# A change to a kernel

A Trainium2 kernel in raw Bass. Each change is traced through the code before it is run; then its result is given, and at the end why.

## The inputs

From the reference program:

~~~python
D_MODEL = 2048
BATCH = 1
SEQ = 256
DEPTH = 1
HG_HEADS = 8
HG_KDIM = 128
HG_VDIM = 128
HG_QF = HG_HEADS * HG_KDIM
HG_WIDTH = HG_HEADS * HG_VDIM
HG_CHUNK = 64
AT_HEADS = 16
AT_KV_HEADS = 2
AT_HEAD_DIM = 64
AT_GROUP = AT_HEADS // AT_KV_HEADS
AT_WIDTH = AT_HEADS * AT_HEAD_DIM
AT_KV_WIDTH = AT_KV_HEADS * AT_HEAD_DIM
WINDOW = 128
BLOCK = 128
D_FF = 4 * D_MODEL
EPS = 1e-6
SPLIT_SIZES = (HG_QF, HG_QF, HG_WIDTH, HG_WIDTH, AT_WIDTH, AT_KV_WIDTH, AT_KV_WIDTH, D_MODEL, D_MODEL)
D_IN = sum(SPLIT_SIZES)
N_DIFF_HEADS = 8
DIFF_QK_DIM = 64
DIFF_V_DIM = 2 * DIFF_QK_DIM
N_DSA_HEADS = 8
DSA_HEAD_DIM = 128
N_IDX_HEADS = 16
IDX_DIM = 64
INDEX_TOPK = 256
D_FF_2 = ((8 * D_MODEL // 3 + 255) // 256) * 256
ROPE_THETA = 500000.0
ROPE_FRACTION = 4
Q_BLOCK = 128
ADA_CHUNKS = 6
RMS_EPS = 1e-6
DIFF_Q = N_DIFF_HEADS * 2 * DIFF_QK_DIM
DIFF_K = N_DIFF_HEADS * 2 * DIFF_QK_DIM
DIFF_V = N_DIFF_HEADS * DIFF_V_DIM
DSA_Q = N_DSA_HEADS * DSA_HEAD_DIM
IDX_K = IDX_DIM
def setup_inputs(seed=0):
    out = dict(first_inputs(seed))
    for name, value in second_inputs(seed + 1).items():
        if name != "x":
            out[name + "_2"] = value
    return out
def setup_inputs(seed=0):
    import zlib
    import numpy as np
    out = dict(_drawn_inputs(seed))
    spreads = {}
    factors = {'q_norm': 3.48,
     'k_norm': 3.366,
     'sinks': 6.792,
     'g_attn_pre_2': 3.259,
     'g_attn_post_2': 4.676,
     'g_ffn_pre_2': 3.479,
     'g_ffn_post_2': 4.841,
     'lambda_q1_2': 64.0,
     'lambda_k1_2': 200.0,
     'lambda_q2_2': 4.103,
     'g_diff_sub_2': 5.543}
    for name, (base, spread) in spreads.items():
        noise = np.random.default_rng([zlib.crc32(name.encode()), seed]).standard_normal(out[name].shape)
        drawn = base * np.exp(spread * noise) if base else spread * noise
        out[name] = __import__('jax').numpy.asarray(drawn.astype(out[name].dtype))
    for name, factor in factors.items():
        out[name] = (out[name] * factor).astype(out[name].dtype)
    return out
~~~

## The kernel

This version passes the check below. Parts that the changes do not touch are left out, as marked.

~~~python
from contextlib import ExitStack
import numpy as np
import concourse.bass as bass
from concourse import mybir
F32 = mybir.dt.float32
F32R = mybir.dt.float32r
I32 = mybir.dt.int32
ACT = mybir.ActivationFunctionType
ALU = mybir.AluOpType
AX = mybir.AxisListType
P = 128
T = 256
D = 2048
ND = D // P
D_FF = 8192
D_FF2 = 5632
EPS = 1e-6
# ... lines 18 to 23 stand in the diff
    0, 16, 32, 48, 64, 80, 96, 112, 120, 121, 122, 123)
NCOL = 124
# ... lines 26 to 30 left out
        self.step = before.step + len(before.steps) if before else 0
# ... lines 32 to 40 left out
N_HALVES = 2 * N_PANELS
# ... lines 42 to 48 stand in the diff
          lambda_k2_2, g_diff_sub_2, w_o_2, w_gate_2, w_up_2, w_down_2,
          k_ident, k_sel, k_spread, k_rot, k_invf, k_alibi, k_causal, k_hmask, k_scan, out, mark=lambda name, ins: ins):
    xt_spill = nc.dram_tensor("xt_spill", (P, ND * T), F32, kind="Internal").ap()
    ctx = ExitStack()
    with ctx:
        base = 16512
        def at(name, shape, dt, kb):
            return nc.alloc_sbuf_tensor_at(name, shape, dt, offset=base + int(kb * 1024))
# ... lines 57 to 59 left out
        hs = at("hs", [P, ND, 2 * T], F32R, 64)
        xt = at("xt", [P, ND, T], F32, 96)
        ada_w = at("ada_w", [P, 2, 1024], F32, 112)
# ... lines 63 to 68 stand in the diff
        oat = at("oat", [P, 8, 2 * T], F32R, 140)
        te = at("te", [P, 4, T], F32, 172)
        ts = at("ts", [P, 4, T], F32, 176)
        gt = at("gt", [P, 4, T], F32, 180)
# ... lines 73 to 79 stand in the diff
        sel = at("sel", [P, 2, 38], F32, 199.5)
# ... lines 81 to 84 left out
        rows1 = at("rows1", [96, P], F32, 202.5)
        rows2 = at("rows2", [NCOL, P], F32, 203)
        cols = at("cols", [P, NCOL + 96], F32, 203.5)
        mod = at("mod", [P, 96], F32, 204.5)
        sm_cols = at("sm_cols", [P, 256], F32, 205)
        lam_in = at("lam_in", [P, 4, 64], F32, 206)
        ada_ring1 = [ada_w[:, 0, :], ada_w[:, 1, :], ada_more1[:, 0, :], ada_more1[:, 1, :]]
        ada_ring2 = [ada_w[:, 0, :], ada_w[:, 1, :], ada_more2[:, 0, :], ada_more2[:, 1, :]]
        bada = cols[:, NCOL:NCOL + 96]
        csil = sm_cols[:, 0:16]
        lbc, omlb = sm_cols[:, 16:24], sm_cols[:, 24:32]
        eps = sm_cols[:, 32:33]
        half_pi = sm_cols[:, 33:34]
        qgain = sm_cols[:, 34:35]
        gdiff = sm_cols[:, 35:36]
        neglam = sm_cols[:, 36:37]
        lamd = sm_cols[:, 38:40]
# ... lines 102 to 107 stand in the diff
        gf = sm_cols[:, 112:128]
        mx = sm_cols[:, 128:144].rearrange("p (b n) -> p b n", b=2)
# ... lines 110 to 113 left out
        m8 = sm_cols[:, 208:224].rearrange("p (b n) -> p b n", b=2)
        iw = sm_cols[:, 224:256].rearrange("p (b n) -> p b n", b=2)
# ... lines 116 to 120 left out
        hmask = at("hmask", [P, T], I32, 120)
        scan1 = at("scan1", [P, T], F32, 121)
        dl = at("dl", [P, 4, 4], F32, 122)
# ... lines 124 to 139 stand in the diff
        red = at("red", [P, T], F32, 183)
        ps = ctx.enter_context(nc.psum_tensor("ps", [P, 8, 512], F32))
        sems = {}
        def sem(name):
            if name not in sems:
                sems[name] = ctx.enter_context(nc.semaphore(name))
            return sems[name]
        raw_loaded = [sem(f"raw_loaded{i}") for i in range(RAW_SLOTS)]
        wh_ready, wl_ready, half_used = sem("wh_ready"), sem("wl_ready"), sem("half_used")
# ... lines 149 to 155 stand in the diff
            return v[:, k0:k0 + (kt or v.shape[1]), :]
# ... lines 157 to 160 left out
        def _(sp):
            slots = raw[:].rearrange("p s (k n) -> p s k n", k=KT_PANEL)
            def load(p, slot, parts):
                sp.wait_ge(wl_ready, 2 * p + 2)
                for n, (c0, width, src) in enumerate(parts):
                    inc = 16 if n < len(parts) - 1 else PANEL_INC - 16 * n
# ... lines 167 to 173 stand in the diff
# ... lines 174 to 237 left out
            sp.wait_ge(sem("out_rows"), 8)
            sp.dma_start(out[0].rearrange("(t p) d -> p t d", p=P), xout[:]).then_inc(sem("out_stored"), 16)
            sp.wait_ge(sem("out_stored"), 16)
# ... lines 241 to 255 stand in the diff
                      + [(Z_AK, 0, 8, feat(C_KN))] + [(Z_HI + 2 * j, 1, 2 * j, feat(C_HG)) for j in range(4)]
# ... lines 257 to 264 left out
        def half(m):
# ... lines 266 to 272 stand in the diff
                   k=lambda g, m: z[half(m), Z_AK + g // 2, :],
# ... lines 274 to 276 left out
        DIFF = dict(groups=4, sm=smw2, pt=pt2, outs=2, tiles=2, free="out_hi", steps=8, s=vsems("diff"),
# ... lines 278 to 314 left out
            pool.wait_ge(sem("setup_funcs"), 3)
            with pool.Fori(0, 2) as chunk:
                ada_chunk(chunk, ada_ring1)
            pool.wait_ge(sem("hs_lo"), ND * (FILL_MIXED + 1))
# ... lines 319 to 324 left out
        def _(pe):
# ... lines 326 to 364 left out
            def norm_sums(k, t):
                if k in AT_ONCE:
                    for j in range(4):
                        pe.wait_ge(sem("squared"), 4 * k + j + 1)
                        for i in range(4):
                            mm = nc.tensor.matmul(ps[:, bank(t, 0), 0:T], ones[:], sq[:, j % 2, i, :],
                                                  start=(j == 0 and i == 0), stop=(j == 3 and i == 3))
                        mm.then_inc(sem("squares_read"), 1)
                else:
                    pe.wait_ge(tile_summed, 4 * t + 4)
                    pe.wait_ge(sem("squares_folded"), 2 * AHEAD.index(k) + 2)
                    for j in range(2):
                        if j:
                            pe.wait_ge(sem("squared"), 4 * k + 4)
                        for i in range(4):
                            mm = nc.tensor.matmul(ps[:, bank(t, 0), 0:T], ones[:], sq[:, j, i, :],
                                                  start=(j == 0 and i == 0), stop=(j == 1 and i == 3))
                    mm.then_inc(sem("norm_summed"), 1)
# ... lines 383 to 401 left out
            def attention(v):
                s, sm, pt, outs = v["s"], v["sm"], v["pt"], v["outs"]
                def scores(g):
                    if g:
# ... lines 406 to 412 stand in the diff
                    pe.wait_ge(s["weighted"], 8 * (g + 1))
# ... lines 414 to 423 stand in the diff
                    for o in range(outs):
                        dst = v["out"](g, o)
# ... lines 426 to 432 left out
                for g in range(v["groups"]):
                    turn(g)
# ... lines 435 to 460 stand in the diff
            step(40, 0, 10, 0, FULL[:3], from_hs, between=query_sums)
# ... lines 462 to 533 left out
                     split=(sem("hs_lo"), ND * FILL_MIXED) if s == 0 else None)
# ... lines 535 to 539 left out
                         split=(sem("hs_lo"), ND * FILL_FFN) if s == 0 else None)
# ... lines 541 to 549 left out
                         split=(sem("hs_lo"), ND * FILL_A) if s == 0 else None)
# ... lines 551 to 583 left out
            for g in range(4):
                if g:
# ... lines 586 to 594 stand in the diff
# ... lines 595 to 602 left out
                         split=(sem("hs_lo"), ND * FILL_ATT) if s == 0 else None)
# ... lines 604 to 610 left out
                         split=(sem("hs_lo"), ND * FILL_F) if s == 0 else None)
# ... lines 612 to 628 left out
        def _(act):
            def feed(h, dp):
                if h >= N_HALVES:
                    return
                slot, q = (h // 2) % RAW_SLOTS, h % 2
                if q == 0:
                    act.wait_ge(raw_loaded[slot], PANEL_INC * (h // 8 + 1) + PANEL_INC // 4 * dp)
                act.wait_ge(half_used, h + 2 * dp + 1)
                nc.scalar.activation(wh[:, h % WH_SLOTS, :], raw[:, slot, HALF * q:HALF * (q + 1)], ACT.Copy
                                     ).then_inc(wh_ready, 1)
            def copy_halves(t, dt, p_end, dp, widths=(P, P, P, P)):
                last = len(widths) - 1
                for n, m in enumerate(widths):
                    if n < last:
                        act.wait_ge(tile_done, 3 * (t + dt) + n + 1)
                    else:
                        act.wait_ge(half_used, 2 * (p_end + dp) + 4)
                    act.wait_ge(tile_summed, 4 * (t + dt) + n + 5)
                    nc.scalar.activation(te[0:m, n, :], ps[0:m, bank(t, n), T:2 * T], ACT.Copy
                                         ).then_inc(half_copied, 1 if n < 3 and n < last else 4 - n)
            def square(k, j, ready, n):
                src, first, _, _ = norms[k]
                act.wait_ge(ready, n)
                if j >= 2:
                    if k in AT_ONCE:
                        act.wait_ge(sem("squares_read"), 4 * AT_ONCE.index(k) + j - 1)
                    else:
                        act.wait_ge(sem("squares_folded"), 2 * AHEAD.index(k) + j - 1)
                buf = j % 2 if k in AT_ONCE else min(j, 1)
                nc.scalar.activation(sq[:, buf, :, :], src[:, first + 4 * j:first + 4 * j + 4, :], ACT.Square
                                     ).then_inc(sem("squared"), 1)
            def norm_root(k, t):
                if k in AT_ONCE:
                    act.wait_ge(sem("squares_read"), 4 * AT_ONCE.index(k) + 4)
                else:
                    act.wait_ge(sem("norm_summed"), AHEAD.index(k) + 1)
                nc.scalar.activation(rstd[:, 0, :], ps[:, bank(t, 0), 0:T], ACT.Sqrt, bias=eps, scale=1.0 / D
                                     ).then_inc(sem("rooted"), 1)
            def last_steps(lay, t0, k, ready, n, halves=8):
                for s in range(4):
                    p = lay + halves // 2 * s
                    for h in range(halves):
                        feed(2 * p + h + 4, 0)
                        if s and h == 2:
                            square(k, s - 1, ready, n + 4 * s)
# ... lines 674 to 680 stand in the diff
                        nc.scalar.activation(ts[:, j % 4, :], ts[:, j % 4, :], ACT.Identity,
                                             bias=shift[:, j:j + 1]).then_inc(sem("shifted"), 1)
                        act.wait_ge(sem("shifted"), (ND if fill == FILL_F else 0) + j + 1)
                    nc.scalar.activation(hs[:, j, 0:T], ts[:, j % 4, :], ACT.Copy).then_inc(sem("hs_hi"), 1)
# ... lines 685 to 697 left out
            def attention(v, high):
                s, sm, pt, outs = v["s"], v["sm"], v["pt"], v["outs"]
                def exps(g):
                    act.wait_ge(s["maxed"], g + 1)
# ... lines 702 to 708 stand in the diff
                        nc.scalar.activation(es[:, g % 2, :], es[:, g % 2, :], ACT.Exp).then_inc(s["expd"], 1)
                exps(0)
                for g in range(v["groups"]):
                    if g + 1 < v["groups"]:
                        exps(g + 1)
                    for o in range(outs):
                        act.wait_ge(s["turned"], outs * g + o + 1)
                        nc.scalar.activation(pt[:, o, :], ps[:, 4 + o, 0:3 * P], ACT.Copy).then_inc(s["pt_ready"], 1)
# ... lines 717 to 736 stand in the diff
            small(invf, k_invf)
            small(rot[:], k_rot)
# ... lines 739 to 782 stand in the diff
                act.wait_ge(sem("hg_shifted"), shifted)
                nc.scalar.activation(eb[:, b, :], ea[:, b, :], ACT.Exp, scale=-1.0).then_inc(sem("hg_exp"), 1)
                nc.scalar.activation(ec[:, b, :], cum[:, lo:lo + n, :], ACT.Exp).then_inc(sem("hg_exp"), 1)
                nc.scalar.activation(ea[:, b, :], ea[:, b, :], ACT.Exp).then_inc(sem("hg_exp"), 1)
# ... lines 787 to 799 left out
                        act.wait_ge(sem("xt_spilled"), 16)
# ... lines 801 to 807 left out
                        act.wait_ge(sem("trig_made"), 6)
# ... lines 809 to 887 left out
            nc.scalar.activation(iw, ps[:, 6, 2 * P:2 * P + 32].rearrange("p (a c) -> p a c", a=2), ACT.Copy,
                                 scale=1.0 / 32).then_inc(sem("v_ready"), 1)
            attention(DIFF, lambda g, t: z[:, Z_DV + 2 * g + t, :])
            for i in range(16):
# ... lines 892 to 898 stand in the diff
# ... lines 899 to 903 left out
                nc.scalar.activation(hs[:, j, 0:T], z[:, Z_DV + j, :], ACT.Copy).then_inc(sem("hs_hi"), 1)
# ... lines 905 to 938 left out
        def _(dve):
            chain = [0]
            def link(ins):
                chain[0] += 1
                ins.then_inc(sem("dve_chain"), 1)
                dve.wait_ge(sem("dve_chain"), chain[0])
                return ins
            def feed(h, dp):
                if h >= N_HALVES:
                    return
                slot, q = (h // 2) % RAW_SLOTS, h % 2
                dve.wait_ge(wh_ready, h + 2 * dp + 1)
                nc.vector.tensor_tensor(wl[:, h % WH_SLOTS, :], raw[:, slot, HALF * q:HALF * (q + 1)],
                                        wh[:, h % WH_SLOTS, :], ALU.subtract).then_inc(wl_ready, 1)
            def total(t, dt, n, dst, m=P, inc=1):
                dve.wait_ge(half_copied, 4 * (t + dt) + n + 1)
                nc.vector.tensor_tensor(dst, ps[0:m, bank(t, n), 0:T], te[0:m, n, :], ALU.add
                                        ).then_inc(tile_summed, inc)
# ... lines 957 to 975 left out
                dve.wait_ge(sem("hs_hi"), ND * fill + j + 1)
                nc.vector.tensor_tensor(hs[:, j, T:2 * T], ts[:, j % 4, :], hs[:, j, 0:T], ALU.subtract
                                        ).then_inc(sem("hs_lo"), 1)
            def norm_fill(k, fill):
                src, first, gain, _ = norms[k]
                rstd_of(k)
                for j in range(ND + 2):
                    if j < ND:
                        if j >= 4:
                            dve.wait_ge(sem("hs_lo"), ND * fill + j - 3)
                        nc.vector.scalar_tensor_tensor(out=ts[:, j % 4, :], in0=src[:, first + j, :],
                                                       scalar=gain[:, j:j + 1], in1=rstd[:, 0, :],
                                                       op0=ALU.mult, op1=ALU.mult).then_inc(sem("hs_value"), 1)
                    if j >= 2:
                        hs_low(fill, j - 2)
# ... lines 991 to 1009 left out
            def pair_scale(ns, banks):
                for i, n in enumerate(ns):
                    t0, _, _, gain = pair_norms[n]
                    dve.wait_ge(sem("pair_spread"), n + 1)
                    nc.vector.scalar_tensor_tensor(out=z[:, t0:t0 + 2, :], in0=z[:, t0:t0 + 2, :], scalar=gain,
                                                   in1=ps[:, banks[i % len(banks)], :].rearrange(
                                                       "p (a t) -> p a t", a=2),
# ... lines 1017 to 1043 stand in the diff
                        link(nc.vector.tensor_tensor(m3, m3, sk, ALU.max))
                        link(nc.vector.tensor_tensor(e3, sk, m3, ALU.subtract))
                    nc.vector.tensor_scalar(nmx[:, b, :], mx[:, b, :], -1.0, None, ALU.mult).then_inc(s["maxed"], 1)
                def weigh(g):
# ... lines 1048 to 1052 left out
                    if v is DIFF:
                        r4 = rs[:, b, :].rearrange("p (h m a) -> p h m a", h=2, m=2)[:, :, 1, :]
# ... lines 1055 to 1067 stand in the diff
                                                               op0=ALU.mult, op1=ALU.add
                                                               ).then_inc(s["weighted"], 1)
# ... lines 1070 to 1076 stand in the diff
                def lows(g):
# ... lines 1078 to 1091 left out
            nc.vector.memset(ones[:], 1.0).then_inc(sem("consts_set"), 1)
            nc.vector.memset(eps, EPS).then_inc(sem("consts_set"), 1)
            nc.vector.memset(half_pi, float(np.pi / 2)).then_inc(sem("consts_set"), 1)
            nc.vector.memset(m8[:, 0, 0:2], 0.0).then_inc(wl_ready, 2 * RAW_SLOTS)
            nc.vector.memset(m8[:, 0, 2:4], 0.0).then_inc(half_used, WH_SLOTS)
# ... lines 1097 to 1122 stand in the diff
            for bits in (9, 11, 24):
                e = 2.0 ** (np.floor(np.log2(rest)) - bits + 1)
# ... lines 1125 to 1131 stand in the diff
                link(nc.vector.tensor_scalar(ang[:], ang[:], invf[:, w:w + 1], None, ALU.mult))
# ... lines 1133 to 1137 left out
                if w:
# ... lines 1139 to 1155 stand in the diff
            def hg_shift(lo, n):
# ... lines 1157 to 1186 left out
                        dve.wait_ge(sem("hg_masks"), 32)
# ... lines 1188 to 1281 left out
                        dve.wait_ge(sem("hs_lo"), ND * FILL_MIXED + j - 3)
# ... lines 1283 to 1380 left out
            for i in range(16):
                dve.wait_ge(sem("idx_relu"), i + 1)
# ... lines 1383 to 1390 stand in the diff
            picked = sem("picked")
            n = 0
            for _ in range(TOPK // 8):
                for find in (True, False):
                    for qt in range(2):
# ... lines 1396 to 1404 stand in the diff
            link(nc.vector.tensor_scalar(sc[:], sc[:], TAKEN / 1.5, -NEG, ALU.is_le, ALU.mult))
# ... lines 1406 to 1413 left out
                dve.wait_ge(sem("hs_hi"), ND * FILL_ATT + j + 1)
                nc.vector.tensor_tensor(hs[:, j, T:2 * T], z[:, Z_DV + j, :], hs[:, j, 0:T], ALU.subtract
                                        ).then_inc(sem("hs_lo"), 1)
# ... lines 1417 to 1457 left out
def constants():
# ... lines 1459 to 1462 left out
    for w, width in enumerate((64, 128)):
        n = width // 4
        freq = np.float32(500000.0) ** (-(np.arange(0, n, 2, dtype=f32) / f32(n)))
        for m in range(P):
# ... lines 1467 to 1469 left out
            elif d < n:
# ... lines 1471 to 1483 stand in the diff
    s, c = p[:, None], (np.arange(T) % P)[None, :]
    return dict(
        k_ident=np.eye(P, dtype=f32),
        k_sel=sel, k_spread=(np.arange(20)[:, None] == np.arange(20 * 64)[None, :] // 64).astype(f32),
        k_rot=rot, k_invf=invf, k_alibi=alibi, k_causal=causal,
        k_hmask=((s <= c) & (s // 64 == c // 64)).astype(np.int32),
        k_scan=np.broadcast_to((np.arange(T) % 64 != 0).astype(f32), (P, T)).copy(),
# ... lines 1491 to 1508 left out
~~~

## The check

Each version is built for the chip and then run in the instruction-level simulator with its race detector on. The run must end, and the outputs must be finite and agree with the reference within bounds. A version can fail by a data race, a semaphore race, a deadlock, NaN or inf, wrong values, a read of memory that it has not written, or a refusal by the build. The simulator fills memory that was never written with NaN and refuses most reads of bytes that still belong to an earlier tile. The race detector takes semaphore waits and drains, with what follows from them, as order. Queue order serves between TensorE's matmuls and transposes, except in the row-tile case below; on another engine it does not order a compute instruction's write after an earlier compute instruction's read, whatever the distance. It also counts as data races, when nothing orders them, two engines on one PSUM bank and 32-partition quadrant, reads included; two matmuls from different row tiles of one tiling mode into one bank and quadrant; and two Pool instructions in which different Q7 cores both read or both write the same 16 partitions, the cores being counted from each operand's start partition. A wait on an engine's compute instruction covers its earlier compute instructions. Most reads of SBUF or PSUM bytes last written under another tensor's name are refused, padding included.

## Change 1, to the kernel above

~~~diff
--- before.py
+++ after.py
@@ -18,6 +18,9 @@
 NEG = -1e30
 TAKEN = -3e38
 TOPK = 64
+SC = 3 * P
+QT = (slice(0, P), slice(P, SC))
+KEYS = (P, T)
 Z_HQ, Z_HF, Z_HI, Z_HG, Z_AQ, Z_AK, Z_AV, Z_MIX = 0, 8, 16, 24, 32, 40, 42, 32
 Z_DQ, Z_DK, Z_DV, Z_SQ, Z_SK, Z_SV, Z_IQ, Z_IK, Z_IW, Z_FF2 = 0, 8, 16, 24, 32, 33, 34, 42, 43, 32
 C_NMIX, C_NFFN, C_GAPRE, C_GAPOST, C_GFPRE, C_GFPOST, C_C, C_LB, C_HG, C_GD, C_QN, C_KN = (
@@ -42,7 +45,8 @@
 WH_SLOTS = 4
 RAW_SLOTS = 4
 PANEL_INC = 64
-N_SMALL = 26
+N_VECTORS = 16
+N_SMALL = 10
 def build(nc, x, norm_mix, w_in, lb_logits, hg_norm, q_norm, k_norm, sinks, w_hg_out, w_at_out,
           w_out, norm_ffn, w_up, w_down, c_2, positions_2, w_ada_2, b_ada_2, g_attn_pre_2,
           g_attn_post_2, g_ffn_pre_2, g_ffn_post_2, w_in_2, lambda_q1_2, lambda_k1_2, lambda_q2_2,
@@ -63,6 +67,7 @@
         ada_acc = at("ada_acc", [P, 1024], F32, 120)
         z = at("z", [P, 48, T], F32, 124)
         xin = at("xin", [P, 2, D], F32, 124)
+        xn = at("xn", [P, 2, D], F32, 140)
         xout = at("xout", [P, 2, D], F32, 124)
         ff = at("ff", [P, 16, 2 * T], F32R, 124)
         ohg = at("ohg", [P, 8, 2 * T], F32R, 124)
@@ -73,7 +78,7 @@
         sq = at("sq", [P, 2, 4, T], F32, 184)
         ada_more1 = at("ada_more1", [P, 2, 1024], F32, 184)
         ada_more2 = at("ada_more2", [P, 2, 1024], F32, 156)
-        mask = at("mask", [P, 2, T], F32, 192)
+        mask = at("mask", [P, SC], F32, 192)
         trig = at("trig", [P, 2, 2, T], F32, 194)
         rot = at("rot", [P, 2, P], F32, 198)
         ident = at("ident", [P, P], F32, 199)
@@ -102,6 +107,7 @@
         lame = sm_cols[:, 40:42]
         invf = sm_cols[:, 42:44]
         sink_b = sm_cols[:, 44:60]
+        x_sum, x_root = sm_cols[:, 60:62], sm_cols[:, 62:64]
         a1 = sm_cols[:, 64:80]
         ga = sm_cols[:, 80:96]
         a2 = sm_cols[:, 96:112]
@@ -124,16 +130,16 @@
         tok = at("tok", [P, 2, 4, P], F32, 172)
         att = at("att", [P, 2, T], F32, 176)
         st = at("st", [P, 2, 3, P], F32, 178)
-        smw1 = at("smw1", [P, 2, 4, 2, T], F32, 96)
+        smw1 = at("smw1", [P, 2, 4, SC], F32, 96)
         pt1 = at("pt1", [P, 4, 3 * P], F32, 112)
         vt1 = at("vt1", [P, 2, P], F32, 118)
-        smw2 = at("smw2", [P, 2, 4, 2, T], F32, 64)
+        smw2 = at("smw2", [P, 2, 4, SC], F32, 64)
         pt2 = at("pt2", [P, 4, 3 * P], F32, 80)
         vtd = at("vtd", [P, 2, 8, P], F32, 86)
         vts = at("vts", [P, 2, P], F32, 94)
-        rl = at("rl", [P, 4, 2, T], F32, 112)
-        sc = at("sc", [P, 2, T], F32, 120)
-        selm = at("selm", [P, 2, T], F32, 122)
+        rl = at("rl", [P, 4, SC], F32, 112)
+        sc = at("sc", [P, SC], F32, 120)
+        selm = at("selm", [P, SC], F32, 122)
         posi = at("posi", [P, T], I32, 180)
         ang = at("ang", [P, T], F32, 181)
         rnd = at("rnd", [P, T], F32, 182)
@@ -149,7 +155,7 @@
         tile_done, half_copied, tile_summed = sem("tile_done"), sem("half_copied"), sem("tile_summed")
         ada_loaded = [sem(f"ada_loaded{i}") for i in range(4)]
         ada_scaled, ada_used, ada_summed, ada_read = sem("ada_scaled"), sem("ada_used"), sem("ada_summed"), sem("ada_read")
-        small_loaded, x_loaded = sem("small_loaded"), sem("x_loaded")
+        vectors_loaded, small_loaded, x_loaded = sem("vectors_loaded"), sem("small_loaded"), [sem("x_loaded0"), sem("x_loaded1")]
         block = ctx.enter_context(nc.Block())
         def kview(w, k0=0, kt=None):
             v = w[0].rearrange("(k p) n -> p k n", p=P)
@@ -167,7 +173,8 @@
                     sp.dma_start(slots[:, slot, :, c0:c0 + width], src).then_inc(raw_loaded[slot], inc)
             def ks(v, k):
                 return v[:, KT_PANEL * k:KT_PANEL * (k + 1)]
-            sp.dma_start(xin[:], x[0].rearrange("(t p) d -> p t d", p=P)).then_inc(x_loaded, 16)
+            for t in range(2):
+                sp.dma_start(xin[:, t, :], x[0, t * P:(t + 1) * P, :]).then_inc(x_loaded[t], 16)
             with sp.Fori(0, 5) as i:
                 for s in range(2):
                     for k in range(4):
@@ -241,15 +248,14 @@
         def feat(i):
             return cols[:, i:i + 1]
         norms = [
-            (xt, 0, cols[:, C_NMIX:C_NMIX + ND], None),
             (xt, 0, cols[:, C_NFFN:C_NFFN + ND], None),
             (xt, 0, a1, mod[:, 0:ND]),
             (z, 0, ga, None),
             (xt, 0, a2, mod[:, 48:48 + ND]),
             (z, Z_FF2, gf, None),
         ]
-        NORM_MIX, NORM_FFN, NORM_A, NORM_MIXED, NORM_F, NORM_FF = range(6)
-        AT_ONCE = [NORM_MIX, NORM_F]
+        NORM_FFN, NORM_A, NORM_MIXED, NORM_F, NORM_FF = range(5)
+        AT_ONCE = [NORM_F]
         AHEAD = [NORM_FFN, NORM_A, NORM_MIXED, NORM_FF]
         FILL_MIX, FILL_MIXED, FILL_FFN, FILL_A, FILL_ATT, FILL_F = range(6)
         pair_norms = ([(Z_AQ + 2 * j, 0, 2 * j, qgain) for j in range(4)]
@@ -266,7 +272,7 @@
             return slice(64 * (m % 2), 64 * (m % 2) + 64)
         def vsems(name):
             return {s: sem(f"{name}_{s}") for s in (
-                "scored", "masked", "maxed", "expd", "weighted", "turned", "pt_ready", "mixed",
+                "scored", "masked", "peaked", "maxed", "expd", "weighted", "turned", "pt_ready", "mixed",
                 "out_hi", "out_lo")}
         SWA = dict(groups=4, sm=smw1, pt=pt1, outs=4, tiles=2, free="out_lo", steps=9, s=vsems("swa"),
                    q=lambda g, m, qt: z[half(m), Z_AQ + 2 * g + m // 2, qt * P:(qt + 1) * P],
@@ -406,7 +412,7 @@
                         pe.wait_ge(s["masked"], 4 * g)
                     for m in range(4):
                         for qt in range(2):
-                            mm = nc.tensor.matmul(ps[:, m, qt * T:(qt + 1) * T], v["q"](g, m, qt), v["k"](g, m),
+                            mm = nc.tensor.matmul(ps[:, m, QT[qt]], v["q"](g, m, qt), v["k"](g, m)[:, 0:KEYS[qt]],
                                                   start=True, stop=True)
                         mm.then_inc(s["scored"], 1)
                 def turn(g):
@@ -414,10 +420,10 @@
                     if g:
                         pe.wait_ge(s[v["free"]], v["tiles"] * g)
                     for o in range(outs):
-                        src = sm[:, g % 2, v["src"](o), :, :]
-                        for i, (qt, kt) in enumerate([(0, 0), (1, 0), (1, 1)]):
+                        src = sm[:, g % 2, v["src"](o), :]
+                        for i in range(3):
                             mm = nc.tensor.transpose(ps[:, 4 + o, i * P:(i + 1) * P],
-                                                     src[:, qt, kt * P:(kt + 1) * P], ident[:])
+                                                     src[:, i * P:(i + 1) * P], ident[:])
                         mm.then_inc(s["turned"], 1)
                 def mix(g):
                     pe.wait_ge(s["pt_ready"], outs * (g + 1))
@@ -435,26 +441,39 @@
                     if g + 2 < v["groups"]:
                         scores(g + 2)
                     mix(g)
-            pe.wait_ge(small_loaded, 16 * N_SMALL)
+            pe.wait_ge(vectors_loaded, 16 * N_VECTORS)
             nc.tensor.transpose(ps[:, 7, 0:96], rows1[:], ident[0:96, 0:96])
             nc.tensor.transpose(ps[:, 7, P:P + NCOL], rows2[:], ident[0:NCOL, 0:NCOL]
                                 ).then_inc(sem("vectors_turned"), 1)
-            pe.wait_ge(x_loaded, 16)
+            def x_turns(src, t, b):
+                for j in range(2):
+                    mm = nc.tensor.transpose(ps[:, b, j * T + t * P:j * T + (t + 1) * P],
+                                             src[:, t, (2 * b + j) * P:(2 * b + j + 1) * P], ident[:])
+                return mm
+            for t in range(2):
+                pe.wait_ge(x_loaded[t], 16)
+                for b in range(8):
+                    if (t, b) == (0, 7):
+                        pe.wait_ge(sem("cols_ready"), 2)
+                    mm = x_turns(xin, t, b)
+                    if t:
+                        mm.then_inc(sem("x_turned"), 1)
+            pe.wait_ge(sem("x_normed"), 2)
             for b in range(8):
-                if b == 7:
-                    pe.wait_ge(sem("cols_ready"), 2)
-                for j in range(2):
-                    for t in range(2):
-                        mm = nc.tensor.transpose(ps[:, b, j * T + t * P:j * T + (t + 1) * P],
-                                                 xin[:, t, (2 * b + j) * P:(2 * b + j + 1) * P], ident[:])
-                mm.then_inc(sem("x_turned"), 1)
-            pe.wait_ge(sem("consts_set"), 3)
-            pe.wait_ge(sem("xt_ready"), 8)
-            norm_sums(NORM_MIX, 0)
-            with pe.Fori(0, 5) as i:
+                pe.wait_ge(sem("xt_ready"), b + 1)
+                for t in range(2):
+                    mm = x_turns(xn, t, b)
+                mm.then_inc(sem("xn_turned"), 1)
+            pe.wait_ge(sem("hs_lo"), 8)
+            for s in range(2):
+                if s:
+                    pe.wait_ge(sem("hs_lo"), ND)
+                step(4 * s, 0, s, 0, FULL, from_hs, split=(sem("hs_lo"), 0) if s == 0 else None)
+            with pe.Fori(1, 3) as i:
                 for s in range(2):
-                    step(4 * s, 8 * i, s, 2 * i, FULL, from_hs,
-                         split=(sem("hs_lo"), ND * FILL_MIX) if s == 0 else None)
+                    step(4 * s, 8 * i, s, 2 * i, FULL, from_hs)
+            for s in range(6, 10):
+                step(4 * s, 0, s, 0, FULL, from_hs)
             def query_sums():
                 pe.wait_ge(tile_summed, 4 * 11 + 4)
                 pair_sums(PN_Q, 4)
@@ -586,9 +605,9 @@
                     pe.wait_ge(sem("idx_relu"), 4 * g)
                 for m in range(4):
                     for qt in range(2):
-                        mm = nc.tensor.matmul(ps[:, m, qt * T:(qt + 1) * T],
+                        mm = nc.tensor.matmul(ps[:, m, QT[qt]],
                                               z[half(m), Z_IQ + 2 * g + m // 2, qt * P:(qt + 1) * P],
-                                              z[half(m), Z_IK, :], start=True, stop=True)
+                                              z[half(m), Z_IK, 0:KEYS[qt]], start=True, stop=True)
                     mm.then_inc(sem("idx_scored"), 1)
             pe.wait_ge(DIFF["s"]["out_hi"], 8)
             pe.wait_ge(sem("idx_relu"), 16)
@@ -674,7 +693,7 @@
                     copy_halves(t0 + s, 0, p + halves // 2, 0)
                 square(k, 3, ready, n + 16)
             def hs_high(fill, shift=None):
-                given = ND * (fill - (fill > FILL_ATT))
+                given = ND * (fill - 1 - (fill > FILL_ATT))
                 for j in range(ND):
                     act.wait_ge(sem("hs_value"), given + j + 1)
                     if shift is not None:
@@ -702,7 +721,7 @@
                     for m in range(4):
                         for qt in range(2):
                             i = 2 * m + qt
-                            p = sm[:, g % 2, m, qt, :]
+                            p = sm[:, g % 2, m, QT[qt]]
                             nc.scalar.activation(p, p, ACT.Exp, bias=nmx[:, g % 2, i:i + 1],
                                                  accum_out=su[:, g % 2, i:i + 1]).then_inc(s["expd"], 1)
                     if v is SWA:
@@ -717,20 +736,41 @@
                     for t in range(v["tiles"]):
                         act.wait_ge(s["mixed"], outs * g + (t + 1) * outs // v["tiles"])
                         nc.scalar.activation(high(g, t), ps[:, 4 + t, 0:T], ACT.Copy).then_inc(s["out_hi"], 1)
-            n_small = [0]
-            def small(dst, src):
-                n_small[0] += 1
-                act.dma_start(dst, src).then_inc(small_loaded, 16)
-            small(ident[:], k_ident)
-            small(rows1[:], b_ada_2[0].rearrange("(r p) -> r p", p=P))
+            loads = {vectors_loaded: 0, small_loaded: 0}
+            def small(dst, src, signal=small_loaded):
+                loads[signal] += 1
+                act.dma_start(dst, src).then_inc(signal, 16)
+            small(ident[:], k_ident, vectors_loaded)
+            small(rows1[:], b_ada_2[0].rearrange("(r p) -> r p", p=P), vectors_loaded)
             for c, v in ((C_NMIX, norm_mix), (C_NFFN, norm_ffn), (C_GAPRE, g_attn_pre_2),
                          (C_GAPOST, g_attn_post_2), (C_GFPRE, g_ffn_pre_2), (C_GFPOST, g_ffn_post_2),
                          (C_C, c_2), (C_LB, lb_logits), (C_HG, hg_norm), (C_GD, g_diff_sub_2)):
                 r = v.rearrange("a (r p) -> (a r) p", p=P)
-                small(rows2[c:c + r.shape[0], :], r)
+                small(rows2[c:c + r.shape[0], :], r, vectors_loaded)
             for h in range(2):
-                small(rows2[C_QN:C_QN + 1, 64 * h:64 * h + 64], q_norm)
-                small(rows2[C_KN:C_KN + 1, 64 * h:64 * h + 64], k_norm)
+                small(rows2[C_QN:C_QN + 1, 64 * h:64 * h + 64], q_norm, vectors_loaded)
+                small(rows2[C_KN:C_KN + 1, 64 * h:64 * h + 64], k_norm, vectors_loaded)
+            act.wait_ge(sem("consts_set"), 3)
+            for t in range(2):
+                act.wait_ge(x_loaded[t], 16)
+                nc.scalar.activation(xn[:, t, :], xin[:, t, :], ACT.Square, accum_out=x_sum[:, t:t + 1]
+                                     ).then_inc(sem("x_squared"), 1)
+            act.wait_ge(sem("x_squared"), 2)
+            nc.scalar.activation(x_root, x_sum, ACT.Sqrt, bias=eps, scale=1.0 / D).then_inc(sem("x_rooted"), 1)
+            act.wait_ge(sem("vectors_turned"), 1)
+            nc.scalar.activation(cols[:, 0:NCOL], ps[:, 7, P:P + NCOL], ACT.Copy).then_inc(sem("cols_ready"), 1)
+            nc.scalar.activation(bada, ps[:, 7, 0:96], ACT.Copy).then_inc(sem("cols_ready"), 1)
+            for h in range(4):
+                feed(h, 0)
+            act.wait_ge(sem("cols_ready"), 2)
+            for j in range(ND):
+                act.wait_ge(sem("xn_turned"), j // 2 + 1)
+                nc.scalar.activation(hs[:, j, 0:T], ps[:, j // 2, (j % 2) * T:(j % 2 + 1) * T], ACT.Copy,
+                                     scale=cols[:, C_NMIX + j:C_NMIX + j + 1]).then_inc(sem("hs_hi"), 1)
+            act.wait_ge(sem("xt_ready"), 8)
+            act.dma_start(xt_spill, xt[:].rearrange("p j t -> p (j t)")).then_inc(sem("xt_spilled"), 16)
+            act.dma_start(hmask[:], k_hmask).then_inc(sem("hg_masks"), 16)
+            act.dma_start(scan1[:], k_scan).then_inc(sem("hg_masks"), 16)
             small(sel[:], k_sel)
             small(mask[:], k_alibi)
             small(posi[:], positions_2.to_broadcast([P, T]))
@@ -739,44 +779,34 @@
             small(sink_b, sinks.to_broadcast([P, 16]))
             for i, v in enumerate((lambda_q1_2, lambda_k1_2, lambda_q2_2, lambda_k2_2)):
                 small(lam_in[:, i, :], v.to_broadcast([P, 64]))
-            assert n_small[0] == N_SMALL, n_small
-            act.wait_ge(sem("vectors_turned"), 1)
-            nc.scalar.activation(cols[:, 0:NCOL], ps[:, 7, P:P + NCOL], ACT.Copy).then_inc(sem("cols_ready"), 1)
-            nc.scalar.activation(bada, ps[:, 7, 0:96], ACT.Copy).then_inc(sem("cols_ready"), 1)
-            for b in range(8):
-                act.wait_ge(sem("x_turned"), b + 1)
-                nc.scalar.activation(xt[:, 2 * b:2 * b + 2, :], ps[:, b, :].rearrange("p (a t) -> p a t", a=2),
-                                     ACT.Copy).then_inc(sem("xt_ready"), 1)
-            act.wait_ge(sem("xt_ready"), 8)
-            act.dma_start(xt_spill, xt[:].rearrange("p j t -> p (j t)")).then_inc(sem("xt_spilled"), 16)
-            act.dma_start(hmask[:], k_hmask).then_inc(sem("hg_masks"), 16)
-            act.dma_start(scan1[:], k_scan).then_inc(sem("hg_masks"), 16)
-            for h in range(4):
-                feed(h, 0)
-            act.wait_ge(sem("consts_set"), 3)
-            act.wait_ge(sem("xt_ready"), 8)
-            for j in range(4):
-                square(NORM_MIX, j, sem("xt_ready"), 8)
-            norm_root(NORM_MIX, 0)
-            hs_high(FILL_MIX)
-            act.wait_ge(sem("setup_values"), 1)
-            nc.scalar.activation(csil, cols[:, C_C:C_C + ND], ACT.Silu).then_inc(sem("setup_funcs"), 1)
-            nc.scalar.activation(lbc, lbc, ACT.Exp).then_inc(sem("setup_funcs"), 1)
-            nc.scalar.activation(lame, lamd, ACT.Exp).then_inc(sem("setup_funcs"), 1)
-            for w in range(2):
+            assert list(loads.values()) == [N_VECTORS, N_SMALL], loads
+            def setup_funcs():
+                act.wait_ge(sem("setup_values"), 1)
+                nc.scalar.activation(csil, cols[:, C_C:C_C + ND], ACT.Silu).then_inc(sem("setup_funcs"), 1)
+                nc.scalar.activation(lbc, lbc, ACT.Exp).then_inc(sem("setup_funcs"), 1)
+                nc.scalar.activation(lame, lamd, ACT.Exp).then_inc(sem("setup_funcs"), 1)
+            def trig_table(w):
                 act.wait_ge(sem("angle_ready"), w + 1)
                 nc.scalar.activation(trig[:, w, 1, :], red[:], ACT.Sin).then_inc(sem("trig_made"), 1)
                 nc.scalar.activation(trig[:, w, 0, :], red[:], ACT.Abs).then_inc(sem("trig_made"), 1)
                 act.wait_ge(sem("trig_made"), 3 * w + 2)
                 nc.scalar.activation(trig[:, w, 0, :], trig[:, w, 0, :], ACT.Sin, bias=half_pi, scale=-1.0
                                      ).then_inc(sem("trig_made"), 1)
+            for s in range(2):
+                for h in range(8):
+                    feed(8 * s + h + 4, 0)
+                    if (s, h) == (0, 7):
+                        setup_funcs()
+                    if s == 1 and h in (3, 7):
+                        trig_table(h // 4)
+                copy_halves(s, 0, 4 * s + 4, 0)
             def two_steps(lay, i, after=None):
                 for s in range(2):
                     p, t = lay.panel + 4 * s, lay.step + s
                     for h in range(8):
                         feed(2 * p + h + 4, 8 * i)
                     copy_halves(t, 2 * i, p + 4, 8 * i)
-            with act.Fori(0, 3) as i:
+            with act.Fori(1, 3) as i:
                 two_steps(L1, i)
             def hg_exps(lo, n, shifted):
                 b = slice(lo % 4, lo % 4 + n)
@@ -892,7 +922,7 @@
                 act.wait_ge(sem("idx_scored"), i + 1)
                 if i >= 4:
                     act.wait_ge(sem("idx_added"), 2 * (i - 3))
-                nc.scalar.activation(rl[:, i % 4, :, :], ps[:, i % 4, :].rearrange("p (a t) -> p a t", a=2), ACT.Relu
+                nc.scalar.activation(rl[:, i % 4, :], ps[:, i % 4, 0:SC], ACT.Relu
                                      ).then_inc(sem("idx_relu"), 1)
             act.wait_ge(DIFF["s"]["out_hi"], 8)
             pair_squares(PN_DIFF)
@@ -1017,27 +1047,28 @@
                                                    op0=ALU.mult, op1=ALU.mult).then_inc(sem("pair_normed"), 1)
             def attention(v, low=None):
                 s, sm, outs = v["s"], v["sm"], v["outs"]
-                flat = mask[:].rearrange("p a t -> p (a t)")
                 def mask_and_max(g):
                     b = g % 2
                     if g >= 2:
                         dve.wait_ge(s["turned"], outs * (g - 1))
                     for m in range(4):
                         dve.wait_ge(s["scored"], 4 * g + m + 1)
-                        dst = sm[:, b, m, :, :].rearrange("p a t -> p (a t)")
+                        dst = sm[:, b, m, :]
                         if v is SWA:
                             slope = float(np.float32(2.0) ** np.float32(-8.0 * (4 * g + m + 1) / 16))
-                            ins = nc.vector.scalar_tensor_tensor(out=dst, in0=flat, scalar=-slope, in1=ps[:, m, :],
+                            ins = nc.vector.scalar_tensor_tensor(out=dst, in0=mask[:], scalar=-slope, in1=ps[:, m, 0:SC],
                                                                  op0=ALU.mult, op1=ALU.add)
                         else:
-                            scale, add = (0.125, flat) if v is DIFF else (
-                                float(P) ** -0.5, selm[:].rearrange("p a t -> p (a t)"))
-                            ins = nc.vector.scalar_tensor_tensor(out=dst, in0=ps[:, m, :], scalar=scale, in1=add,
+                            scale, add = (0.125, mask) if v is DIFF else (float(P) ** -0.5, selm)
+                            ins = nc.vector.scalar_tensor_tensor(out=dst, in0=ps[:, m, 0:SC], scalar=scale, in1=add[:],
                                                                  op0=ALU.mult, op1=ALU.add)
                         ins.then_inc(s["masked"], 1)
                     dve.wait_ge(s["masked"], 4 * g + 4)
-                    link(nc.vector.tensor_reduce(mx[:, b, :], sm[:, b, :, :, :].rearrange("p m a t -> p (m a) t"),
-                                                 AX.X, ALU.max))
+                    for qt in range(2):
+                        ins = nc.vector.tensor_reduce(mx[:, b, :].rearrange("p (m a) -> p m a", a=2)[:, :, qt],
+                                                      sm[:, b, :, QT[qt]], AX.X, ALU.max)
+                        ins.then_inc(s["peaked"], 1)
+                    dve.wait_ge(s["peaked"], 2 * g + 2)
                     if v is SWA:
                         sk = sink_b[:, 4 * g:4 * g + 4].unsqueeze(2).to_broadcast([P, 4, 2])
                         m3, e3 = (a[:, b, :].rearrange("p (m a) -> p m a", a=2) for a in (mx, es))
@@ -1055,13 +1086,13 @@
                         link(nc.vector.tensor_scalar(r4, r4, neglam, None, ALU.mult))
                         for h in range(2):
                             for qt in range(2):
-                                p2 = sm[:, b, 2 * h + 1, qt, :]
+                                p2 = sm[:, b, 2 * h + 1, QT[qt]]
                                 i = 4 * h + 2 + qt
                                 nc.vector.tensor_scalar(p2, p2, rs[:, b, i:i + 1], None, ALU.mult
                                                         ).then_inc(s["weighted"], 1)
                         for h in range(2):
                             for qt in range(2):
-                                p1, p2 = sm[:, b, 2 * h, qt, :], sm[:, b, 2 * h + 1, qt, :]
+                                p1, p2 = sm[:, b, 2 * h, QT[qt]], sm[:, b, 2 * h + 1, QT[qt]]
                                 i = 4 * h + qt
                                 dve.wait_ge(s["weighted"], 8 * g + 2 * h + qt + 1)
                                 nc.vector.scalar_tensor_tensor(out=p1, in0=p1, scalar=rs[:, b, i:i + 1], in1=p2,
@@ -1070,7 +1101,7 @@
                     else:
                         for m in range(4):
                             for qt in range(2):
-                                p = sm[:, b, m, qt, :]
+                                p = sm[:, b, m, QT[qt]]
                                 i = 2 * m + qt
                                 nc.vector.tensor_scalar(p, p, rs[:, b, i:i + 1], None, ALU.mult
                                                         ).then_inc(s["weighted"], 1)
@@ -1097,26 +1128,39 @@
             nc.vector.memset(m8[:, 0, 4:6], 0.0).then_inc(tile_summed, 8)
             nc.vector.memset(m8[:, 0, 6:8], 0.0).then_inc(ada_used, 4)
             nc.vector.memset(m8[:, 1, 0:2], 0.0).then_inc(ada_summed, 1)
+            dve.wait_ge(sem("x_rooted"), 1)
+            link(nc.vector.reciprocal(x_root, x_root))
+            for t in range(2):
+                nc.vector.tensor_scalar(xn[:, t, :], xin[:, t, :], x_root[:, t:t + 1], None, ALU.mult
+                                        ).then_inc(sem("x_normed"), 1)
+            for b in range(8):
+                dve.wait_ge(sem("x_turned"), b + 1)
+                nc.vector.tensor_copy(xt[:, 2 * b:2 * b + 2, :], ps[:, b, :].rearrange("p (a t) -> p a t", a=2)
+                                      ).then_inc(sem("xt_ready"), 1)
             for h in range(4):
                 feed(h, 0)
-            dve.wait_ge(sem("consts_set"), 3)
-            dve.wait_ge(sem("xt_ready"), 8)
-            dve.wait_ge(sem("cols_ready"), 2)
-            norm_fill(NORM_MIX, FILL_MIX)
-            link(nc.vector.tensor_tensor(lbc, cols[:, C_LB:C_LB + 8], cols[:, C_LB:C_LB + 8], ALU.subtract))
-            link(nc.vector.tensor_tensor(lam_in[:, 0, :], lam_in[:, 0, :], lam_in[:, 1, :], ALU.mult))
-            link(nc.vector.tensor_tensor(lam_in[:, 1, :], lam_in[:, 2, :], lam_in[:, 3, :], ALU.mult))
-            link(nc.vector.tensor_reduce(lamd, lam_in[:, 0:2, :], AX.X, ALU.add))
-            nc.vector.tensor_scalar(qgain, feat(C_QN), 0.125, None, ALU.mult).then_inc(sem("setup_values"), 1)
+            for j in range(ND):
+                dve.wait_ge(sem("hs_hi"), j + 1)
+                nc.vector.scalar_tensor_tensor(out=hs[:, j, T:2 * T], in0=ps[:, j // 2, (j % 2) * T:(j % 2 + 1) * T],
+                                               scalar=cols[:, C_NMIX + j:C_NMIX + j + 1], in1=hs[:, j, 0:T],
+                                               op0=ALU.mult, op1=ALU.subtract).then_inc(sem("hs_lo"), 1)
             lam_init = 0.8 - 0.6 * float(np.exp(-0.3 * 0))
-            link(nc.vector.tensor_scalar(gdiff, feat(C_GD), 1.0 - lam_init, None, ALU.mult))
-            dve.wait_ge(sem("setup_funcs"), 3)
-            link(nc.vector.reciprocal(omlb, lbc))
-            link(nc.vector.tensor_tensor(lbc, lbc, omlb, ALU.mult))
-            link(nc.vector.tensor_tensor(lbc, lbc, lbc, ALU.subtract))
-            link(nc.vector.tensor_scalar(omlb, lbc, -1.0, 1.0, ALU.mult, ALU.add))
-            link(nc.vector.tensor_tensor(neglam, lame[:, 1:2], lame[:, 0:1], ALU.subtract))
-            link(nc.vector.tensor_scalar(neglam, neglam, -lam_init, None, ALU.add))
+            def setup_first():
+                dve.wait_ge(small_loaded, 16 * N_SMALL)
+                link(nc.vector.tensor_tensor(lbc, cols[:, C_LB:C_LB + 8], cols[:, C_LB:C_LB + 8], ALU.subtract))
+                link(nc.vector.tensor_tensor(lam_in[:, 0, :], lam_in[:, 0, :], lam_in[:, 1, :], ALU.mult))
+                link(nc.vector.tensor_tensor(lam_in[:, 1, :], lam_in[:, 2, :], lam_in[:, 3, :], ALU.mult))
+                link(nc.vector.tensor_reduce(lamd, lam_in[:, 0:2, :], AX.X, ALU.add))
+                link(nc.vector.tensor_scalar(gdiff, feat(C_GD), 1.0 - lam_init, None, ALU.mult))
+                nc.vector.tensor_scalar(qgain, feat(C_QN), 0.125, None, ALU.mult).then_inc(sem("setup_values"), 1)
+            def setup_second():
+                dve.wait_ge(sem("setup_funcs"), 3)
+                link(nc.vector.reciprocal(omlb, lbc))
+                link(nc.vector.tensor_tensor(lbc, lbc, omlb, ALU.mult))
+                link(nc.vector.tensor_tensor(lbc, lbc, lbc, ALU.subtract))
+                link(nc.vector.tensor_scalar(omlb, lbc, -1.0, 1.0, ALU.mult, ALU.add))
+                link(nc.vector.tensor_tensor(neglam, lame[:, 1:2], lame[:, 0:1], ALU.subtract))
+                link(nc.vector.tensor_scalar(neglam, neglam, -lam_init, None, ALU.add))
             two_pi = 2 * np.pi
             parts = []
             rest = two_pi
@@ -1125,7 +1169,7 @@
                 parts.append(float(np.float32(np.floor(rest / e) * e)))
                 rest -= parts[-1]
             magic = 1.5 * 2.0 ** 23
-            for w in range(2):
+            def angles(w):
                 if w:
                     dve.wait_ge(sem("angle_ready"), 1)
                 link(nc.vector.tensor_copy(ang[:], posi[:]))
@@ -1139,17 +1183,26 @@
                     dve.wait_ge(sem("trig_made"), 3)
                 nc.vector.tensor_scalar(red[:], ang[:], 3.1415925, -3.1415925, ALU.min, ALU.max
                                         ).then_inc(sem("angle_ready"), 1)
-            dve.wait_ge(sem("trig_made"), 6)
+            def to_z(i, s, t):
+                for n in range(4):
+                    total(t, 2 * i, n, z[:, 8 * i + 4 * s + n, :])
+            for s in range(2):
+                for h in range(8):
+                    feed(8 * s + h + 4, 0)
+                    if (s, h) == (0, 5):
+                        setup_first()
+                    if (s, h) == (1, 0):
+                        setup_second()
+                    if s == 1 and h in (1, 5):
+                        angles(h // 4)
+                to_z(0, s, s)
             def two_steps(lay, i, finish):
                 for s in range(2):
                     p, t = lay.panel + 4 * s, lay.step + s
                     for h in range(8):
                         feed(2 * p + h + 4, 8 * i)
                     finish(i, s, t)
-            def to_z(i, s, t):
-                for n in range(4):
-                    total(t, 2 * i, n, z[:, 8 * i + 4 * s + n, :])
-            with dve.Fori(0, 3) as i:
+            with dve.Fori(1, 3) as i:
                 two_steps(L1, i, to_z)
             def chunked(a):
                 return a.rearrange("p h (c t) -> p (h c) t", t=64)
@@ -1383,8 +1436,8 @@
                 for qt in range(2):
                     if i:
                         dve.wait_ge(sem("idx_added"), 2 * i + qt - 1)
-                    nc.vector.scalar_tensor_tensor(out=sc[:, qt, :], in0=rl[:, i % 4, qt, :],
-                                                   scalar=iw[:, qt, i:i + 1], in1=sc[:, qt, :],
+                    nc.vector.scalar_tensor_tensor(out=sc[:, QT[qt]], in0=rl[:, i % 4, QT[qt]],
+                                                   scalar=iw[:, qt, i:i + 1], in1=sc[:, QT[qt]],
                                                    op0=ALU.mult, op1=ALU.add).then_inc(sem("idx_added"), 1)
             dve.wait_ge(sem("idx_added"), 32)
             mark("score", link(nc.vector.memset(m8[:, 0, :], 0.0)))
@@ -1396,9 +1449,9 @@
                         if n >= 2:
                             dve.wait_ge(picked, n - 1)
                         if find:
-                            ins = nc.vector.max(m8[:, qt, :], sc[:, qt, :])
+                            ins = nc.vector.max(m8[:, qt, :], sc[:, QT[qt]])
                         else:
-                            ins = nc.vector.match_replace(sc[:, qt, :], m8[:, qt, :], sc[:, qt, :], TAKEN)
+                            ins = nc.vector.match_replace(sc[:, QT[qt]], m8[:, qt, :], sc[:, QT[qt]], TAKEN)
                         ins.then_inc(picked, 1)
                         n += 1
             dve.wait_ge(picked, n)
@@ -1471,13 +1524,9 @@
                 rot[m - n // 2, w, m] = 1.0
             if d < n:
                 invf[m, w] = freq[d % (n // 2)]
-    key = np.arange(T)
-    causal = np.zeros((P, 2, T), f32)
-    alibi = np.zeros((P, 2, T), f32)
-    for qt in range(2):
-        dist = (qt * P + p)[:, None] - key[None, :]
-        causal[:, qt] = np.where(dist >= 0, 0.0, NEG)
-        alibi[:, qt] = np.where((dist >= 0) & (dist < 128), dist, 3e30)
+    dist = np.concatenate([(qt * P + p)[:, None] - np.arange(KEYS[qt])[None, :] for qt in range(2)], axis=1)
+    causal = np.where(dist >= 0, 0.0, NEG).astype(f32)
+    alibi = np.where((dist >= 0) & (dist < 128), dist, 3e30).astype(f32)
     sel = np.zeros((P, 2, 38), f32)
     sel[:64, 0, 18] = sel[64:, 0, 19] = 1.0
     sel[:, 1, 18:20] = 0.5
~~~

### Trace

1. Hunks in order.
- Constants: `SC` = 384, `QT` = columns 0:128 and 128:384, `KEYS` = 128, 256.
- Counts: `N_SMALL` 26 becomes `N_VECTORS` 16 plus `N_SMALL` 10.
- Memory: `xn` at 140; `mask`, `smw1`, `smw2`, `rl`, `sc`, `selm` shrink to 384 columns; `x_sum`, `x_root` in `sm_cols` 60:64.
- Semaphores: `vectors_loaded`, two `x_loaded`, `peaked`, `x_squared`, `x_rooted`, `x_normed`, `xn_turned`.
- SP: `xin` arrives in two DMAs.
- Norm list: `NORM_MIX` is dropped and indices shift; `hs_high` recounts.
- PE: scores, turns and index scores use 384 columns; `xin` and then `xn` are transposed through banks 0 to 7; the first ten steps are peeled.
- ACT: squares, root, `cols`, high halves of `hs` from PSUM, spill, small loads, and setup inside the first two steps.
- DVE: `xn`, `xt`, low halves of `hs` from PSUM, setup and angles inside the steps; narrower attention and top-k.
- Host constants are concatenated to 384 columns.

2. Load counts. On `vectors_loaded`: ident, rows1, ten vectors and 2 x 2 norm halves, making 16. On `small_loaded`: sel, mask, posi, invf, rot, sink_b and four lambda rows, making 10. Both equal the constants, so the assert holds.

3. Moved readers of the small loads. The old PE wait on 26 loads is gone. DVE now has `dve.wait_ge(small_loaded, 16 * N_SMALL)` in `setup_first` at (s, h) = (0, 5). `angles` comes at s = 1, after it, so `posi` and `invf` are covered, and `lam_in` is read after that line. PE's `query_sums` waits for `tile_summed` 4*11+4, incremented by DVE well past that wait, which covers `sel` for that use.

4. Bytes. `xn` holds 16 KiB, 140 to 156, above `xin` at 124 to 140. `z` covers both, but `to_z(0, ...)` writes only after `half_copied`, which follows matmuls that follow the transposes. `mask` at 192 ends at 193.5, below `trig` at 194. `posi`, `ang`, `rnd`, `red` occupy 180 to 184 and are used before the third step; `te` is 172 to 176. No overlap turns up here.

5. Start-up cycle? ACT waits `consts_set` 3 (three DVE memsets that wait for nothing printed), then both `x_loaded`, squares, and root. DVE waits `x_rooted` 1, then makes `xn`. PE at (t, b) = (0, 7) waits `cols_ready` 2, which ACT raises after `vectors_turned`, an earlier PE instruction. `x_turned` reaches 8 only in t = 1; DVE copies banks and raises `xt_ready`; PE turns `xn` bank by bank under `xt_ready` b+1. ACT's first four `feed` calls precede its `hs` loop, and DVE's four come after `xt_ready`. Initial credits come from `memset ... then_inc(wl_ready, 2 * RAW_SLOTS)` and `half_used`. Every wait has an earlier raiser, so no circle appears.

6. First transposes against readers. Bank 0 is written at t = 0 and t = 1, then `x_turned` = 1 lets DVE copy 512 columns. PE rewrites bank 0 only after `xt_ready` 1. Bank 7 is read by ACT for `cols` and `bada`; PE re-enters only at `cols_ready` 2. These PE accesses are separated from the readers.

7. `xn` itself: ACT's Square writes it as scratch, and DVE rewrites it after `x_rooted`, which follows `x_squared` 2. `x_root` is inverted under `link`, so the scale reads a finished value. PE waits `x_normed` 2. Ordered.

8. High and low halves of `hs`, both read from PSUM. ACT: `act.wait_ge(sem("xn_turned"), j // 2 + 1)`, then reads `ps[:, j // 2, (j % 2) * T:...]` and raises `hs_hi`. DVE: `dve.wait_ge(sem("hs_hi"), j + 1)`, then reads the same slice and raises `hs_lo`. Does anything part the engines within one bank?
- j = 0: ACT waits `xn_turned` 1, reads bank 0 columns 0:256, `hs_hi` = 1. DVE j = 0 may now read bank 0 columns 0:256.
- j = 1: ACT waits `xn_turned` 1 again, already met, and reads bank 0 columns 256:512. It waits for nothing from DVE. DVE's j = 0 required only `hs_hi` 1, so it does not follow ACT's j = 1 either.
- j = 8 and 9: the same in bank 4; `xn_turned` 5 serves both, DVE j = 8 asks `hs_hi` 9 while ACT j = 9 is free.
- j = 14 and 15: the same in bank 7.
All 128 partitions are touched, hence every quadrant. The Trainium skill's PSUM page says that ScalarE read with VectorE read on one bank and quadrant collides, disjoint columns included. Eight such unordered pairs exist.

9. Could an edge elsewhere order them? Before this loop DVE's last wait on ACT is `wh_ready` from `feed`, raised before ACT's first `hs` read. ACT's `xn_turned` leads back through PE to `xt_ready`, raised by DVE before its `hs` loop. `hs_lo` is awaited by PE only at 8 and 16, later. Neither direction is ordered. By contrast, `copy_halves` and `total` hand over a whole bank, n by n, with `half_copied`.

10. PE after that loop. `hs_lo` 8 means DVE has finished j = 0 to 7, banks 0 to 3; `bank` itself is left out, so its tile placement cannot be checked. Steps count 2 + 2*2 + 4 = 10, as before. `hs_value` has no FILL_MIX, and `given` gives 0 for FILL_MIXED.

11. Attention. Turn slices 0:128, 128:256, 256:384 are (0,0), (1,0), (1,1), matching `QT` and the host concatenation. Causal (query tile 0, key tile 1) is wholly masked, so dropping it preserves values. The two reduces write alternating columns of `mx` and `peaked` reaches 2g+2 before use. The initial fill of `sc` is left out. In the top-k, find and replace for one tile are two apart, with `picked` n-1 covering the predecessor. Nothing wrong is visible.

12. Weighing: the step 8 pairs hold on every schedule and occur before the first matmul step. Two engines on one bank and quadrant without order count as a data race, reads included, and no earlier fault was found. The forecast is a data race, a PSUM bank conflict between ACT's odd j and DVE's even j.

Verdict before the run: it fails with a data race (chance of passing: 8 in 100).

### Result

The version failed with a data race.

~~~text
PsumBankConflict: PSUM bank conflict (core 0): DVE READ(ps) and the earlier Activation READ(ps) both use PSUM bank 0, partitions 0-31, and nothing orders them: the earlier instruction is Activation instruction #27 and engine DVE is only synchronized with Activation instructions through #26.
Prior Instruction I-12659 : ACT Activation wait:S[xn_turned]>=1 out=[dt.float32r@hs_52_set+512:[[8192, 128], [1, 256]]] in=[dt.float32@ps_set+256:[[4096, 128], [1, 256]], 0, dt.float32@cols_80_set+1:[[220, 128], [1, 1]], 0] func=ActivationFunctionType.Copy  update:S[hs_hi]++1
Current Instruction I-17379 : DVE TensorScalarPtr wait:S[hs_hi]>=1 out=[dt.float32r@hs_52_set+256:[[8192, 128], [1, 256]]] in=[dt.float32@ps_set:[[4096, 128], [1, 256]], dt.float32@cols_80_set:[[220, 128], [1, 1]], dt.float32r@hs_52_set:[[8192, 128], [1, 256]]] op0=AluOpType.mult reverse0=False op1=AluOpType.subtract reverse1=False apply_transpose=False is_tensor_scalar_addr=False is_scalar_tensor_tensor=True is_tensor_tensor_scan=False negate_second_output=False  update:S[hs_lo]++1
~~~

## Trying a fix

Step 8 found it. Activation #27 is ACT's j = 1, `xn_turned` >= 1, reading bank 0 from column 256; DVE's j = 0, `hs_hi` >= 1, knows ACT only through #26, its j = 0. DVE must await both of ACT's reads of a bank.

~~~diff
--- before.py
+++ after.py
@@ -1141,5 +1141,5 @@
                 feed(h, 0)
             for j in range(ND):
-                dve.wait_ge(sem("hs_hi"), j + 1)
+                dve.wait_ge(sem("hs_hi"), 2 * (j // 2) + 2)
                 nc.vector.scalar_tensor_tensor(out=hs[:, j, T:2 * T], in0=ps[:, j // 2, (j % 2) * T:(j % 2 + 1) * T],
                                                scalar=cols[:, C_NMIX + j:C_NMIX + j + 1], in1=hs[:, j, 0:T],
~~~

DVE now asks `hs_hi` 2, 2, 4, 4 up to 16, 16, so both ACT reads of a bank precede either DVE read of it. ACT waits for nothing from this DVE loop and raises exactly 16, so no circle or short count appears. PE's `hs_lo` waits keep their meaning. The remaining risk is a fault hidden behind this one, in the left-out bank placement, the peeled steps or the shrunken attention tiles. Chance of passing: 77 in 100.

The patched version passed the check.

The run confirms that holding DVE until both ACT reads of a bank are done closes the race, and that this check finds no second fault behind it; the patched version was not run on a chip. The patch cures the fault and adds order only for even `j`; odd `j` already had it. Given up is the overlap of ACT's odd read with DVE's even one. ACT may still read the next bank meanwhile.

## Why change 1 failed

The Trainium skill's PSUM page decides this: two engines on one bank and 32-partition quadrant collide, ScalarE read with VectorE read included, even at disjoint columns. Before the change only ACT read these banks to fill `xt`. DVE's `hs_low` took its operands from `ts` and `hs` in SBUF, so a handover by single `j` sufficed.

A run on a chip would be harmed if the reads overlap. The skill page reports `PSUM_COLLISION`, status 1004 and mostly wrong data for colliding readers. This kernel was not run on a chip.

The trace in hindsight. Steps 8 and 9 decided it. The count of eight pairs stands on recount.

One listing in step 1 is false: "the first ten steps are peeled". Steps 0 and 1 and steps 6 to 9 are peeled, six in all; `pe.Fori(1, 3)` still runs the other four. Step 10 counts the ten correctly as 2 + 2*2 + 4.

Step 12 says that the pairs occur before the first matmul step. That holds only for banks 0 to 3: PE may begin step 0 at `hs_lo` 8, and the pairs in banks 4 to 7 come after that value. The verdict does not change.

Step 9 says that PE awaits `hs_lo` only at 8 and 16. The printed lines do not support the word "only": step 0 is also given `split=(sem("hs_lo"), 0)`, and what `step` waits for with it stands on left-out lines. The verdict does not need it, since ACT's `hs` loop waits only for `xn_turned`, which PE raises before any of these waits.

Step 10 left `bank` open and step 11 the initial fill of `sc`, both on left-out lines; the verdict needed neither. The failing run shows only the race reported first. The patched version passed with the later attention changes in it, so the check found no fault in them either.

To carry over. When a change lets two engines access one PSUM bank in column slices on the same 32-partition quadrant, reads included, check that every pair of their accesses to that bank and quadrant is ordered one way or the other. A wait for the matching slice does not order the other engine's next slice.
